# A change to a kernel

A Trainium2 kernel in Tile. Each change is traced through the code before it is run; then its result is given, and at the end why.

## The inputs

From the reference program:

~~~python
D_MODEL = 1024
BATCH = 1
SEQ = 512
DEPTH = 4
N_MIXERS = 3
D_FF = 4 * D_MODEL
Q_BLOCK = 128
ROPE_BASE = 10000.0
EPS = 1e-6
NEG_INF = -1e30
MLA_HEADS = 8
MLA_Q_RANK = 256
MLA_KV_RANK = 128
MLA_NOPE = 128
MLA_ROPE = 64
MLA_V = 128
SB_HEADS = 16
SB_HEAD_DIM = D_MODEL // SB_HEADS
RET_HEADS = 4
RET_KEY_DIM = D_MODEL // RET_HEADS
RET_VAL_DIM = 2 * D_MODEL // RET_HEADS
RET_CHUNK = 128
N_MLA_LAYERS = (DEPTH + 2) // 3
N_SB_LAYERS = (DEPTH + 1) // 3
N_RET_LAYERS = DEPTH // 3
kernel_name = "hybrid_mla_stickbreak_retention_trunk"
_drawn_inputs = setup_inputs
def setup_inputs(seed: int = 0) -> dict:
    key = jax.random.key(seed)
    ks = jax.random.split(key, 24)
    def dense(k, shape, fan_in, gain=1.0):
        return jax.random.normal(k, shape, jnp.float32) * (gain * fan_in ** -0.5)
    def gains(k, shape):
        return 1.0 + 0.05 * jax.random.normal(k, shape, jnp.float32)
    hk = RET_HEADS * RET_KEY_DIM
    hv = RET_HEADS * RET_VAL_DIM
    return {
        "x": jax.random.normal(ks[0], (BATCH, SEQ, D_MODEL), jnp.float32),
        "c": jax.random.normal(ks[1], (BATCH, D_MODEL), jnp.float32),
        "positions": jnp.broadcast_to(jnp.arange(SEQ, dtype=jnp.int32), (BATCH, SEQ)),
        "ada_w": dense(ks[2], (DEPTH, D_MODEL, 6 * D_MODEL), D_MODEL, 0.5),
        "ada_b": 0.01 * jax.random.normal(ks[3], (DEPTH, 6 * D_MODEL), jnp.float32),
        "norm_g": gains(ks[4], (DEPTH, 4, D_MODEL)),
        "ffn_w1": dense(ks[5], (DEPTH, D_MODEL, D_FF), D_MODEL),
        "ffn_w2": dense(ks[6], (DEPTH, D_FF, D_MODEL), D_FF),
        "mla_w_in": dense(ks[7], (N_MLA_LAYERS, D_MODEL, MLA_Q_RANK + MLA_KV_RANK + MLA_ROPE), D_MODEL),
        "mla_q_norm": gains(ks[8], (N_MLA_LAYERS, MLA_Q_RANK)),
        "mla_kv_norm": gains(ks[9], (N_MLA_LAYERS, MLA_KV_RANK)),
        "mla_w_q_up": dense(ks[10], (N_MLA_LAYERS, MLA_Q_RANK, MLA_HEADS * (MLA_NOPE + MLA_ROPE)), MLA_Q_RANK),
        "mla_w_kv_up": dense(ks[11], (N_MLA_LAYERS, MLA_KV_RANK, MLA_HEADS * (MLA_NOPE + MLA_V)), MLA_KV_RANK),
        "mla_w_out": dense(ks[12], (N_MLA_LAYERS, MLA_HEADS * MLA_V, D_MODEL), MLA_HEADS * MLA_V),
        "sb_w_in": dense(ks[13], (N_SB_LAYERS, D_MODEL, 3 * SB_HEADS * SB_HEAD_DIM), D_MODEL),
        "sb_w_out": dense(ks[14], (N_SB_LAYERS, SB_HEADS * SB_HEAD_DIM, D_MODEL), SB_HEADS * SB_HEAD_DIM),
        "ret_w_in": dense(ks[15], (N_RET_LAYERS, D_MODEL, 2 * hk + 2 * hv), D_MODEL),
        "ret_gn_g": gains(ks[16], (N_RET_LAYERS, hv)),
        "ret_w_out": dense(ks[17], (N_RET_LAYERS, hv, D_MODEL), hv),
    }
def setup_inputs(seed=0):
    import zlib
    import numpy as np
    out = dict(_drawn_inputs(seed))
    spreads = {}
    factors = {'mla_q_norm': 7.699, 'ret_gn_g': 4.521}
    for name, (base, spread) in spreads.items():
        noise = np.random.default_rng([zlib.crc32(name.encode()), seed]).standard_normal(out[name].shape)
        drawn = base * np.exp(spread * noise) if base else spread * noise
        out[name] = __import__('jax').numpy.asarray(drawn.astype(out[name].dtype))
    for name, factor in factors.items():
        out[name] = (out[name] * factor).astype(out[name].dtype)
    return out
~~~

## The kernel

This version passes the check below.

~~~python
from contextlib import ExitStack
import concourse.bass as bass
import concourse.tile as tile
from concourse import mybir
from concourse.masks import make_identity
from concourse._compat import with_exitstack
F32 = mybir.dt.float32
F32R = mybir.dt.float32r
I32 = mybir.dt.int32
AF = mybir.ActivationFunctionType
ALU = mybir.AluOpType
P = 128
S = 512
D = 1024
TB = S // P
KB = D // P
DFF = 4 * D
EPS = 1e-6
NEG = -1e30
MIXERS = ("mla", "sb", "ret", "mla")
MLA_SCALE = float(192.0 ** -0.5)
SB_SCALE = 0.125
NU = 52
INV_2PI = 0.15915494309189535
MAGIC = 12582912.0
TWO_PI = (6.28125, 0.0019350051879882812, 3.019916050561733e-07)
PI_LO = 3.1415925
class Trunk:
    def __init__(self, ctx, tc, ins, out, mixers):
        self.tc, self.nc = tc, tc.nc
        self.out, self.mixers = out, mixers
        self.__dict__.update({"d_" + k: v for k, v in ins.items()})
        pool = lambda name, bufs, **kw: ctx.enter_context(tc.tile_pool(name=name, bufs=bufs, **kw))
        self.cp = pool("const", 1)
        self.upool = pool("u", NU)
        self.rawp = pool("raw", 4)
        self.whp = pool("wh", 5)
        self.wlp = pool("wl", 5)
        self.rowp = pool("rows", 1)
        self.gp = pool("gains", 1)
        self.dp = pool("spill", 1, space=bass.MemoryType.DRAM)
        self.adap = pool("ada", 2)
        self.stp = pool("st", 12)
        self.ropep = pool("rope", 1)
        self.psp = {"acc": pool("ps4", 4, space=bass.MemoryType.PSUM)}
        self.psp["mmp"] = self.psp["trp"] = pool("psm", 4, space=bass.MemoryType.PSUM)
    def u(self, dtype=F32, name="u"):
        return self.upool.tile([P, 512], dtype, tag="u", name=name)
    def st(self, n, name="st"):
        return self.stp.tile([P, 8], F32, tag="st", name=name)[:, 0:n]
    def bank(self, name):
        return self.psp[name].tile([P, 512], F32, tag="ps", name=name)
    def acc(self):
        return self.bank("acc")
    def mmp(self):
        return self.bank("mmp")
    def trp(self):
        return self.bank("trp")
    def split(self, hi, lo, src):
        self.nc.scalar.copy(hi, src)
        self.nc.vector.tensor_sub(lo, src, hi.bitcast(F32))
    def mm3(self, ps, l, r, start, stop):
        mm = self.nc.tensor.matmul
        first = mm(ps, l[0], r[0], start=start, stop=False)
        mm(ps, l[0], r[1], start=False, stop=False)
        mm(ps, l[1], r[0], start=False, stop=stop)
        return first
    def load_w(self, src, shape, gain=None):
        a, b = shape
        raw = self.rawp.tile([P, 1024], F32, tag="raw", name="raw")
        rv = raw[:, 0:a * b].rearrange("p (a b) -> p a b", a=a)
        self.nc.sync.dma_start(out=rv, in_=src)
        hi = self.whp.tile([P, 1024], F32R, tag="wh", name="wh")
        lo = self.wlp.tile([P, 1024], F32R, tag="wl", name="wl")
        hv = hi[:, 0:a * b].rearrange("p (a b) -> p a b", a=a)
        lv = lo[:, 0:a * b].rearrange("p (a b) -> p a b", a=a)
        if gain is None:
            self.split(hi[:, 0:a * b], lo[:, 0:a * b], raw[:, 0:a * b])
        else:
            for i in range(a):
                self.nc.scalar.activation(hv[:, i], rv[:, i], AF.Copy, scale=gain[:, i:i + 1])
                self.nc.vector.scalar_tensor_tensor(
                    lv[:, i], rv[:, i], gain[:, i:i + 1], hv[:, i].bitcast(F32), ALU.mult, ALU.subtract)
        return hv, lv
    def rstd(self, ss, n_inv=1.0, ss2=None):
        w = ss.shape[-1]
        v, r = self.st(w, "var"), self.st(w, "rstd")
        if ss2 is not None:
            self.nc.gpsimd.tensor_scalar(v, ss, ss2, EPS, ALU.add, ALU.add)
        else:
            self.nc.gpsimd.tensor_scalar(v, ss, n_inv, EPS, ALU.mult, ALU.add)
        self.nc.gpsimd.tensor_tensor(r, v, self.mhalf[:, 0:w], ALU.pow)
        return r
    def sumsq(self, src, acc_out, scale=1.0):
        junk = self.junkp.tile([P, 512], F32, tag="junk", name="junk")
        self.nc.scalar.activation(junk[:, 0:src.shape[-1]], src, AF.Square, scale=scale, accum_out=acc_out)
    def setup(self, ctx):
        nc, cp = self.nc, self.cp
        self.junkp = ctx.enter_context(self.tc.tile_pool(name="junk", bufs=1))
        cT = cp.tile([P, KB], F32, name="cT")
        nc.sync.dma_start(out=cT, in_=self.d_c.rearrange("o (kb p) -> p (o kb)", p=P))
        pos_i = cp.tile([P, TB], I32, name="pos_i")
        nc.sync.dma_start(out=pos_i, in_=self.d_positions.rearrange("o (tb p) -> p (o tb)", p=P))
        self.freq = cp.tile([P, 4], F32, name="freq")
        nc.sync.dma_start(out=self.freq, in_=self.d_freq)
        self.ident = cp.tile([P, P], F32, name="ident")
        make_identity(nc, self.ident)
        self.onesf = cp.tile([P, P], F32, name="onesf")
        nc.vector.memset(self.onesf, 1.0)
        self.ones = cp.tile([P, P], F32R, name="ones")
        nc.vector.tensor_copy(self.ones, self.onesf)
        self.mhalf = cp.tile([P, 8], F32, name="mhalf")
        nc.vector.memset(self.mhalf, -0.5)
        csg = cp.tile([P, KB], F32, name="csg")
        nc.scalar.activation(csg, cT, AF.Sigmoid)
        self.cond = cp.tile([P, KB], F32, name="cond")
        nc.vector.tensor_mul(self.cond, cT, csg)
        self.binit, self.nbias = [], 0
        for i in range(2):
            b = cp.tile([P, 512], F32, name=f"binit{i}")
            nc.gpsimd.memset(b, 0.0)
            self.binit.append(b)
        self.posc = cp.tile([P, TB], F32, name="posc")
        nc.vector.tensor_copy(self.posc, pos_i)
        self.mask = cp.tile([P, 512], F32, name="mask")
        nc.gpsimd.memset(self.mask, 0.0)
        nc.gpsimd.affine_select(out=self.mask[:, 384:512], in_=self.mask[:, 384:512], pattern=[[-1, P]],
                                compare_op=ALU.is_ge, fill=NEG, base=0, channel_multiplier=1)
        self.smask = cp.tile([P, P], F32, name="smask")
        nc.gpsimd.memset(self.smask, 0.0)
        nc.gpsimd.affine_select(out=self.smask, in_=self.smask, pattern=[[-1, P]],
                                compare_op=ALU.is_ge, fill=NEG, base=-1, channel_multiplier=1)
    def load_x(self):
        xv = self.d_x.rearrange("o (tb p) d -> p (o tb) d", p=P)
        self.xd = None
        self.x = [[self.u(name="x") for _ in (0, 1)] for _ in range(TB)]
        for tb in range(TB):
            for k in (0, 1):
                self.nc.sync.dma_start(out=self.x[tb][k], in_=xv[:, tb, k * 512:k * 512 + 512])
    def spill_x(self):
        if self.xd is None:
            self.xd = []
            return
        self.xd = [[self.dp.tile([P, 512], F32, tag=f"x{tb}{k}", name=f"x{tb}{k}") for k in (0, 1)]
                   for tb in range(TB)]
        for tb in range(TB):
            for k in (0, 1):
                self.nc.sync.dma_start(out=self.xd[tb][k], in_=self.x[tb][k])
        self.x = None
    def reload_x(self, after):
        self.x = [[self.u(name="x") for _ in (0, 1)] for _ in range(TB)]
        xv = self.d_x.rearrange("o (tb p) d -> p (o tb) d", p=P)
        for tb in range(TB):
            for k in (0, 1):
                src = self.xd[tb][k] if self.xd else xv[:, tb, k * 512:k * 512 + 512]
                self.after(self.nc.sync.dma_start(out=self.x[tb][k], in_=src), after)
    def after(self, ins, first):
        self.tc.add_manual_dep(ins.ins, first.ins.name, mybir.DependencyInfo(
            mybir.DependencyClass.NoSync, mybir.DependencyReason.SCHED_ONLY), reason="room on chip")
    def ada_group(self, l, col, finish, n_pe=0):
        nc = self.nc
        b = self.binit[self.nbias % 2]
        self.nbias += 1
        nc.sync.dma_start(out=b[0:1, :], in_=self.d_ada_b[l:l + 1, col:col + 512])
        w = self.d_ada_w[l].rearrange("(kb p) n -> p kb n", p=P)
        a = self.adap.tile([P, 512], F32, tag="acc", name="adaacc")
        ps = self.trp() if n_pe else None
        n_dve = KB - n_pe
        for c in range(4):
            raw = self.rawp.tile([P, 1024], F32, tag="raw", name="adaraw")
            rv = raw.rearrange("p (a b) -> p a b", a=2)
            nc.sync.dma_start(out=rv, in_=w[:, 2 * c:2 * c + 2, col:col + 512])
            for i in range(2):
                kb = 2 * c + i
                if kb < n_dve:
                    nc.vector.scalar_tensor_tensor(
                        a, rv[:, i], self.cond[:, kb:kb + 1], b if kb == 0 else a, ALU.mult, ALU.add)
                else:
                    cb = self.condb[:, kb * P - 512:kb * P - 384]
                    nc.tensor.matmul(ps, cb, rv[:, i], start=kb == n_dve, stop=False)
            if c < 3:
                yield
        hi = self.adap.tile([P, 512], F32R, tag="ahi", name="ahi", bufs=1)
        lo = self.adap.tile([P, 512], F32R, tag="alo", name="alo", bufs=1)
        self.split(hi, lo, a)
        ps = ps or self.trp()
        nc.tensor.matmul(ps, self.ones, hi, start=n_pe == 0, stop=False)
        nc.tensor.matmul(ps, self.ones, lo, start=False, stop=True)
        finish(ps)
    ROWS = {"S": 1, "sh": 0, "G": 2}
    def row_finish(self, name, l, part, half, ps, dst, parts):
        nc = self.nc
        if name == "sh":
            nc.scalar.copy(dst, ps[0:parts])
            return
        i = 2 * part + (name == "G")
        g = self.gp.tile([P, 512], F32, tag="g", name="grow")[0:parts]
        src = self.d_norm_g[l, i:i + 1, half * 512:half * 512 + 512]
        nc.sync.dma_start(out=g, in_=src.broadcast_to([parts, 512]))
        if name == "S":
            nc.vector.scalar_tensor_tensor(dst, ps[0:parts], 1.0, g, ALU.add, ALU.mult)
        else:
            nc.vector.tensor_mul(dst, ps[0:parts], g)
    def new_row(self, name):
        return self.rowp.tile([P, D], F32, tag=name, name="row" + name)
    def ada_direct(self, l, part, names, rows, n_pe):
        for name in names:
            rows[name] = self.new_row(name)
            for half in (0, 1):
                cols = slice(half * 512, half * 512 + 512)
                for _ in self.ada_group(l, (3 * part + self.ROWS[name]) * D + half * 512, lambda ps: self.row_finish(
                        name, l, part, half, ps, rows[name][:, cols], P), n_pe):
                    pass
    def ada_steps(self, l, parts, n_pe=0):
        parked = {p: {n: self.dp.tile([1, D], F32, tag=f"row{l}{p}{n}", name=f"row{l}{p}{n}") for n in self.ROWS}
                  for p in parts}
        def go():
            for p in parts:
                for name in ("S", "sh", "G"):
                    for half in (0, 1):
                        cols = slice(half * 512, half * 512 + 512)
                        t = self.gp.tile([P, 512], F32, tag="ro", name="rowout")[0:1]
                        yield from self.ada_group(l, (3 * p + self.ROWS[name]) * D + half * 512,
                                                  lambda ps: self.row_finish(name, l, p, half, ps, t, 1), n_pe)
                        self.nc.sync.dma_start(out=parked[p][name][:, cols], in_=t)
                        yield
        return parked, go()
    def load_rows(self, parked, names, rows):
        for n in names:
            rows[n] = self.new_row(n)
            self.nc.sync.dma_start(out=rows[n], in_=parked[n].broadcast_to([P, D]))
    def new_h(self):
        self.h = [(self.u(F32R, "hh"), self.u(F32R, "hl")) for _ in range(KB)]
    def pre_norm_tb(self, rows, tb):
        nc = self.nc
        if tb == 0:
            self.new_h()
        xs = self.x[tb]
        ss = self.st(2, "ssx")
        xg = []
        for k in (0, 1):
            self.sumsq(xs[k], ss[:, k:k + 1], scale=1.0 / 32.0)
            t = self.u(name="xg")
            nc.vector.tensor_mul(t, xs[k], rows["S"][:, k * 512:k * 512 + 512])
            xg.append(t)
        r = self.rstd(ss[:, 0:1], ss2=ss[:, 1:2])
        for k in (0, 1):
            nc.vector.scalar_tensor_tensor(
                xg[k], xg[k], r, rows["sh"][:, k * 512:k * 512 + 512], ALU.mult, ALU.add)
            ps = self.trp()
            for j in range(4):
                nc.tensor.transpose(ps[:, j * P:j * P + P], xg[k][:, j * P:j * P + P], self.ident)
            for j in range(4):
                hh, hl = self.h[4 * k + j]
                self.split(hh[:, tb * P:tb * P + P], hl[:, tb * P:tb * P + P], ps[:, j * P:j * P + P])
    def y_half(self, G, tb, half, ps, ypart, st):
        nc = self.nc
        g = G[:, half * 512:half * 512 + 512]
        if ypart is None:
            self.sumsq(ps, st[:, half:half + 1], scale=1.0 / 32.0)
            yg = self.u(name="yg")
            nc.vector.tensor_mul(yg, ps, g)
        else:
            yg = ypart
            nc.vector.tensor_add(yg, ps, yg)
            self.sumsq(yg, st[:, half:half + 1], scale=1.0 / 32.0)
            nc.vector.tensor_mul(yg, yg, g)
        return yg
    def post_norm_tb(self, tb, ygs, st):
        r = self.rstd(st[:, 0:1], ss2=st[:, 1:2])
        for k in (0, 1):
            x = self.x[tb][k]
            self.nc.vector.scalar_tensor_tensor(x, ygs[k], r, x, ALU.mult, ALU.add)
    def out_proj(self, G, lhs, wsrc, nkb, ypart, tail, gain=None, reload=False):
        before, each = tail
        before()
        ygs = [[None, None] for _ in range(TB)]
        sts = [self.st(2, "ssy") for _ in range(TB)]
        for half in (0, 1):
            accs = [self.acc() for _ in range(TB)]
            tail_kb = 8 if half == 1 else 0
            for kb in range(0, nkb - tail_kb, 2):
                w = self.load_w(wsrc(kb, half), (2, 512), None if gain is None else gain[:, kb:kb + 2])
                for i in (0, 1):
                    l = lhs(kb + i)
                    for tb in range(TB):
                        sl = slice(tb * P, tb * P + P)
                        first = self.mm3(accs[tb], (l[0][:, sl], l[1][:, sl]), (w[0][:, i], w[1][:, i]),
                                         kb + i == 0, kb + i == nkb - 1)
                        if reload and kb == nkb - 6 and tb == 0:
                            reload = self.reload_x(first)
            if half == 0:
                for tb in range(TB):
                    ygs[tb][0] = self.y_half(G, tb, 0, accs[tb], ypart and ypart[tb][0], sts[tb])
            else:
                ws = [self.load_w(wsrc(kb, half), (2, 512), None if gain is None else gain[:, kb:kb + 2]) for kb in range(nkb - tail_kb, nkb, 2)]
                for tb in range(TB):
                    sl = slice(tb * P, tb * P + P)
                    for kb in range(nkb - tail_kb, nkb):
                        w = ws[(kb - nkb + tail_kb) // 2]
                        i = kb % 2
                        l = lhs(kb)
                        self.mm3(accs[tb], (l[0][:, sl], l[1][:, sl]), (w[0][:, i], w[1][:, i]),
                                 kb == 0, kb == nkb - 1)
                    ygs[tb][1] = self.y_half(G, tb, 1, accs[tb], ypart and ypart[tb][1], sts[tb])
                    self.post_norm_tb(tb, ygs[tb], sts[tb])
                    each(tb)
    def ffn(self, l, rows, tail, bg, tables):
        nc = self.nc
        w1 = self.d_ffn_w1[l].rearrange("(kb p) f -> p kb f", p=P)
        w2 = self.d_ffn_w2[l].rearrange("(fb p) n -> p fb n", p=P)
        h = self.h
        ypart = None
        for q in range(4):
            h1 = []
            def ffn1(fb, w, parts):
                if len(h1) <= fb:
                    h1.append((self.u(F32R, "h1h"), self.u(F32R, "h1l")))
                hh, hl = h1[fb]
                for sl in parts:
                    n = sl.stop - sl.start
                    ps = self.mmp()[:, 0:n]
                    for kb in range(KB):
                        self.mm3(ps, (w[0][:, kb], w[1][:, kb]), (h[kb][0][:, sl], h[kb][1][:, sl]),
                                 kb == 0, kb == KB - 1)
                    r = self.u(name="relu")[:, 0:n]
                    nc.scalar.activation(r, ps, AF.Relu)
                    nc.vector.tensor_mul(r, ps, r)
                    self.split(hh[:, sl], hl[:, sl], r)
            def wq(fb):
                f0 = (8 * q + fb) * P
                w = self.load_w(w1[:, :, f0:f0 + P], (KB, P))
                next(bg, None)
                return w
            fb = 0
            if q == 0:
                ws = [wq(i) for i in range(4)]
                for sl in (slice(0, 256), slice(256, 512)):
                    for i in range(4):
                        ffn1(i, ws[i], [sl])
                fb = 4
            while fb < 8:
                ffn1(fb, wq(fb), [slice(0, 512)])
                fb += 1
                if q == 1 and fb == 4:
                    tables()
            src = lambda kb, half: w2[:, 8 * q + kb:8 * q + kb + 2, half * 512:half * 512 + 512]
            if q < 3:
                if q == 0:
                    ypart = [[None, None] for _ in range(TB)]
                for half in (0, 1):
                    accs = [self.acc() for _ in range(TB)]
                    for kb in range(0, 8, 2):
                        w = self.load_w(src(kb, half), (2, 512))
                        next(bg, None)
                        for i in (0, 1):
                            for tb in range(TB):
                                sl = slice(tb * P, tb * P + P)
                                self.mm3(accs[tb], (h1[kb + i][0][:, sl], h1[kb + i][1][:, sl]),
                                         (w[0][:, i], w[1][:, i]), kb + i == 0, kb + i == 7)
                    for tb in range(TB):
                        if q == 0:
                            ypart[tb][half] = self.u(name="y")
                            nc.scalar.copy(ypart[tb][half], accs[tb])
                        else:
                            nc.vector.tensor_add(ypart[tb][half], accs[tb], ypart[tb][half])
            else:
                self.out_proj(rows["G"], lambda kb: h1[kb], src, 8, ypart, tail)
    def sincos(self, a, n, sin_out, cos_out):
        nc = self.nc
        g = nc.vector
        k, t = (self.u(name="ropet")[:, 0:n] for _ in range(2))
        for unit in (4096.0, 1.0):
            g.tensor_scalar(k, a, INV_2PI / unit, MAGIC, ALU.mult, ALU.add)
            g.tensor_scalar(k, k, -MAGIC, None, ALU.add)
            for c in TWO_PI:
                g.tensor_scalar(t, k, -c * unit, None, ALU.mult)
                nc.vector.tensor_add(a, a, t)
        g.tensor_scalar(a, a, PI_LO, -PI_LO, ALU.min, ALU.max)
        nc.scalar.activation(sin_out, a, AF.Sin)
        nc.scalar.activation(t, a, AF.Sin, scale=0.5)
        nc.vector.tensor_mul(t, t, t)
        g.tensor_scalar(cos_out, t, -2.0, 1.0, ALU.mult, ALU.add)
    def rope_T(self, col):
        nc = self.nc
        pi = self.u(I32, "posi")
        nc.sync.dma_start(out=pi, in_=self.d_positions.broadcast_to([P, S]))
        a = self.u(name="angle")
        nc.vector.tensor_copy(a, pi)
        nc.vector.tensor_scalar(a, a, self.freq[:, col:col + 1], None, ALU.mult)
        self.sn = self.ropep.tile([P, S], F32, tag="sinT", name="sinT")
        self.cs = self.ropep.tile([P, S], F32, tag="cosT", name="cosT")
        self.sincos(a, S, self.sn, self.cs)
    def ret_tables(self):
        self.rope_T(1)
    def mla_tables(self):
        nc = self.nc
        self.rope_T(0)
        nc.vector.tensor_scalar(self.sn, self.sn, self.freq[:, 2:3], None, ALU.mult)
        frow = self.ropep.tile([P, 32], F32, tag="frow", name="frow")
        nc.sync.dma_start(out=frow, in_=self.d_freq_row.broadcast_to([P, 32]))
        self.snk = self.ropep.tile([P, TB, 64], F32, tag="snk", name="snk")
        self.csk = self.ropep.tile([P, TB, 64], F32, tag="csk", name="csk")
        a, sk, ck = (self.u(name="ropek")[:, 0:128] for _ in range(3))
        for tb in range(TB):
            nc.vector.tensor_scalar(a[:, tb * 32:tb * 32 + 32], frow, self.posc[:, tb:tb + 1], None, ALU.mult)
        self.sincos(a, 128, sk, ck)
        skv, ckv = (t.rearrange("p (t c) -> p t c", t=TB) for t in (sk, ck))
        for o, sign in ((0, -1.0), (32, 1.0)):
            nc.vector.tensor_scalar(self.snk[:, :, o:o + 32], skv, sign, None, ALU.mult)
            nc.vector.tensor_scalar(self.csk[:, :, o:o + 32], ckv, 1.0, None, ALU.mult)
    def mla(self, j, rows, tail, bg, begin):
        nc = self.nc
        h = self.h
        w_in = self.d_mla_w_in[j].rearrange("(kb p) n -> p kb n", p=P)
        wi = [self.load_w(w_in[:, 2 * c:2 * c + 2, :], (2, 448)) for c in range(4)]
        gq = self.ropep.tile([P, 2], F32, tag="gq", name="gq")
        nc.sync.dma_start(out=gq, in_=self.d_mla_q_norm[j].rearrange("(kb p) -> p kb", p=P))
        gkv = self.ropep.tile([P, 1], F32, tag="gkv", name="gkv")
        nc.sync.dma_start(out=gkv, in_=self.d_mla_kv_norm[j].rearrange("(p o) -> p o", o=1))
        sn, cs = self.sn, self.cs
        begin()
        lat = [self.u(name="lat") for _ in range(TB)]
        for tb in range(TB):
            sl = slice(tb * P, tb * P + P)
            ps = self.acc()
            for kb in range(KB):
                w = wi[kb // 2]
                i = kb % 2
                self.mm3(ps[:, 0:448], (h[kb][0][:, sl], h[kb][1][:, sl]), (w[0][:, i], w[1][:, i]),
                         kb == 0, kb == KB - 1)
            sq, skv_ = self.st(1, "ssq"), self.st(1, "sskv")
            self.sumsq(ps[:, 0:256], sq, 1.0 / 16.0)
            self.sumsq(ps[:, 256:384], skv_)
            rq, rkv = self.rstd(sq), self.rstd(skv_, 1.0 / 128.0)
            l = lat[tb]
            nc.vector.tensor_scalar(l[:, 0:256], ps[:, 0:256], rq, None, ALU.mult)
            nc.vector.tensor_scalar(l[:, 256:384], ps[:, 256:384], rkv, None, ALU.mult)
            t = self.junkp.tile([P, 64], F32, tag="kpe", name="kpe")
            kp = ps[:, 384:448]
            swap = kp.rearrange("p (a c) -> p a c", a=2)[:, ::-1, :]
            nc.vector.tensor_mul(t.rearrange("p (a c) -> p a c", a=2), swap,
                                 self.snk[:, tb].rearrange("p (a c) -> p a c", a=2))
            nc.vector.tensor_mul(l[:, 384:448], kp, self.csk[:, tb])
            nc.vector.tensor_add(l[:, 448:512], l[:, 384:448], t)
            nc.vector.tensor_add(l[:, 384:448], l[:, 384:448], t)
        latT = [None] * 4
        for b in (2, 0, 1, 3):
            ps = self.trp()
            for tb in range(TB):
                nc.tensor.transpose(ps[:, tb * P:tb * P + P], lat[tb][:, b * P:b * P + P], self.ident)
            latT[b] = (self.u(F32R, "lath"), self.u(F32R, "latl"))
            self.split(latT[b][0], latT[b][1], ps)
        qT, kvT, kpT = latT[0:2], latT[2], latT[3]
        wq = self.d_mla_w_q_up[j].rearrange("(kb p) n -> p kb n", p=P)
        wkv = self.d_mla_w_kv_up[j].rearrange("p (o n) -> p o n", o=1)
        H = [{} for _ in range(8)]
        grp, pair = {}, {}
        def A(hd):
            s, e = H[hd], hd % 2
            if hd % 4 == 0:
                wk = self.load_w(wkv[:, :, hd * 256:hd * 256 + 1024], (1, 1024), gain=gkv)
                grp["wk"] = [w[:, 0].rearrange("p (h t c) -> p h t c", h=4, t=2) for w in wk]
                grp["V"] = []
            wk = grp["wk"]
            psk = self.mmp()
            self.mm3(psk, (wk[0][:, hd % 4, 0], wk[1][:, hd % 4, 0]), kvT, True, True)
            s["k"] = (self.u(F32R, "knh"), self.u(F32R, "knl"))
            self.split(s["k"][0], s["k"][1], psk)
            if e == 0:
                pair["w"], pe, sw = self.load_wq(wq[:, :, hd * 192:hd * 192 + 384], gq)
                ps1, ps2 = self.mmp(), self.mmp()
                for ps, x in ((ps1, pe), (ps2, sw)):
                    for kb in (0, 1):
                        self.mm3(ps, (x[0][:, kb], x[1][:, kb]), qT[kb], kb == 0, kb == 1)
                t1, t2 = self.u(name="qpe1"), self.u(name="qpe2")
                nc.vector.tensor_mul(t1, ps1, cs)
                nc.vector.tensor_mul(t2, ps2, sn)
                nc.vector.tensor_add(t1, t1, t2)
                for i in (0, 1):
                    t = self.u(F32R, "qpe")
                    own, other = (slice(0, 64), slice(64, 128)) if i == 0 else (slice(64, 128), slice(0, 64))
                    nc.scalar.copy(t[own], t1[own])
                    nc.vector.tensor_sub(t[other], t1[own], t[own].bitcast(F32))
                    H[hd + i]["qp"] = t
            wv = pair["w"]
            psq = self.mmp()
            for kb in (0, 1):
                self.mm3(psq, (wv[0][:, kb, e], wv[1][:, kb, e]), qT[kb], kb == 0, kb == 1)
            s["q"] = (self.u(F32R, "qnh"), self.u(F32R, "qnl"))
            self.split(s["q"][0], s["q"][1], psq)
            if hd % 4 == 0:
                for tb in range(TB):
                    sl = slice(tb * P, tb * P + P)
                    ps = self.mmp()
                    self.mm3(ps, (kvT[0][:, sl], kvT[1][:, sl]), (wk[0][:, :, 1], wk[1][:, :, 1]), True, True)
                    v = (self.u(F32R, "vh"), self.u(F32R, "vl"))
                    self.split(v[0], v[1], ps)
                    grp["V"].append(v)
            s["V"] = [tuple(x[:, hd % 4 * P:hd % 4 * P + P] for x in v) for v in grp["V"]]
        def B(hd):
            s = H[hd]
            s["rows"], s["z"] = self.softmax_rows(s["q"], s["k"], s["qp"], kpT)
        def B2(hd):
            s = H[hd]
            r = self.st(4, "rz")
            nc.vector.reciprocal(r, s["z"])
            for qb, e in enumerate(s["rows"]):
                nc.vector.tensor_scalar(e, e, r[:, qb:qb + 1], None, ALU.mult)
        def C1(hd):
            H[hd]["pT"] = self.to_T(H[hd]["rows"])
        def C2(hd):
            s = H[hd]
            ps = self.mmp()
            self.av(ps, s["V"], s["pT"])
            s["o"] = self.u(name="oT")
            nc.scalar.copy(s["o"], ps)
        self.pipeline(8, A, B, B2, C1, C2, bg)
        wo = self.d_mla_w_out[j].rearrange("(kb p) n -> p kb n", p=P)
        self.proj_out_T([s["o"] for s in H], wo, rows, tail)
    def pipeline(self, n, A, B, B2, C1, C2, bg):
        A(0)
        for t in range(n + 2):
            if 1 <= t <= n:
                B2(t - 1)
            if t < n:
                B(t)
            if t + 1 < n:
                A(t + 1)
            if t >= 2:
                C2(t - 2)
            if 1 <= t <= n:
                C1(t - 1)
            for _ in range(3):
                next(bg, None)
        for _ in bg:
            pass
    def load_wq(self, src, gain):
        nc = self.nc
        raw = self.rawp.tile([P, 1024], F32, tag="raw", name="raw")
        rv = raw[:, 0:768].rearrange("p (k h c) -> p k h c", k=2, h=2)
        nc.sync.dma_start(out=raw[:, 0:768].rearrange("p (k c) -> p k c", k=2), in_=src)
        parts = [self.whp.tile([P, 1024], F32R, tag="wh", name="wh"),
                 self.wlp.tile([P, 1024], F32R, tag="wl", name="wl")]
        views = [t.rearrange("p (k c) -> p k c", k=2) for t in parts]
        for k in (0, 1):
            g = gain[:, k:k + 1]
            for c0, c1, o0, o1 in ((0, P, 0, 256), (P, 192, 256, 384)):
                hi, lo = (v[:, k, o0:o1].rearrange("p (h c) -> p h c", h=2) for v in views)
                nc.scalar.activation(hi, rv[:, k, :, c0:c1], AF.Copy, scale=g)
                nc.vector.scalar_tensor_tensor(lo, rv[:, k, :, c0:c1], g, hi.bitcast(F32), ALU.mult, ALU.subtract)
            for v in views:
                a = v[:, k, 256:384].rearrange("p (h t c) -> p h t c", h=2, t=2)
                b = v[:, k, 384:512].rearrange("p (h t c) -> p h t c", h=2, t=2)
                for t in (0, 1):
                    nc.gpsimd.tensor_scalar(b[:, :, t], a[:, :, 1 - t].bitcast(F32), 1.0, None, ALU.mult)
        return ([v[:, :, 0:256].rearrange("p k (h c) -> p k h c", h=2) for v in views],
                [v[:, :, 256:384] for v in views], [v[:, :, 384:512] for v in views])
    def proj_out_T(self, oT, wo, rows, tail, gain=None):
        parts = {}
        def lhs(kb):
            if kb not in parts:
                parts[kb] = (self.u(F32R, "oh"), self.u(F32R, "ol"))
                self.split(parts[kb][0], parts[kb][1], oT[kb])
            return parts[kb]
        self.out_proj(rows["G"], lhs, lambda kb, half: wo[:, kb:kb + 2, half * 512:half * 512 + 512],
                      len(oT), None, tail, gain, reload=True)
    def softmax_rows(self, qn, kn, qp, kpT):
        nc = self.nc
        mm = nc.tensor.matmul
        rows = []
        m, z = self.st(4, "max"), self.st(4, "sum")
        for qb in range(TB):
            n = (qb + 1) * P
            sl = slice(qb * P, qb * P + P)
            ps = self.acc()[:, 0:n]
            self.mm3(ps, (qn[0][:, sl], qn[1][:, sl]), (kn[0][:, 0:n], kn[1][:, 0:n]), True, False)
            mm(ps, qp[:, sl], kpT[0][:, 0:n], start=False, stop=False)
            mm(ps, qp[:, sl], kpT[1][:, 0:n], start=False, stop=True)
            if qb == 0:
                t = self.u(name="probs")
                e = t[:, 0:P]
            elif qb == 1:
                e = t[:, P:3 * P]
            else:
                e = self.u(name="probs")[:, 0:n]
            nc.vector.tensor_tensor_reduce(e, ps, self.mask[:, 384 - qb * P:512], 1.0, NEG, ALU.add, ALU.max,
                                           m[:, qb:qb + 1])
            rows.append(e)
        nc.gpsimd.tensor_scalar(m, m, -MLA_SCALE, None, ALU.mult)
        for qb, e in enumerate(rows):
            nc.scalar.activation(e, e, AF.Exp, bias=m[:, qb:qb + 1], scale=MLA_SCALE, accum_out=z[:, qb:qb + 1])
        return rows, z
    def to_T(self, rows):
        nc = self.nc
        out = []
        for g in (0, 1):
            banks = []
            for kbs in ([0, 1],) if g == 0 else ([0, 1], [2, 3]):
                ps = self.trp()
                off, spans = 0, []
                for kb in kbs:
                    start = off
                    for qb in (2 * g, 2 * g + 1):
                        if qb >= kb:
                            nc.tensor.transpose(ps[:, off:off + P], rows[qb][:, kb * P:kb * P + P], self.ident)
                            off += P
                    spans.append((start, off))
                hi, lo = self.u(F32R, "pTh"), self.u(F32R, "pTl")
                self.split(hi[:, 0:off], lo[:, 0:off], ps[:, 0:off])
                for a, b in spans:
                    banks.append((hi[:, a:b], lo[:, a:b], 256 * (g + 1) - (b - a)))
            out.append(banks)
        return out
    def av(self, ps, V, pT):
        mm = self.nc.tensor.matmul
        for banks in pT:
            calls = []
            for kb, (hi, lo, q0) in enumerate(banks):
                n = hi.shape[-1]
                o = ps[:, q0:q0 + n]
                calls.append([(o, V[kb][0], hi), (o, V[kb][0], lo), (o, V[kb][1], hi)])
            full = [c for cs_ in calls if cs_[0][2].shape[-1] == 256 for c in cs_]
            part = [c for cs_ in calls if cs_[0][2].shape[-1] != 256 for c in cs_]
            order = full[:1] + part + full[1:]
            for i, (o, l, r) in enumerate(order):
                mm(o, l, r, start=i == 0, stop=i == len(order) - 1)
    def sb(self, j, rows_, tail, bg, begin):
        nc = self.nc
        mm = nc.tensor.matmul
        h = self.h
        w = self.d_sb_w_in[j].rearrange("(kb p) n -> p kb n", p=P)
        lo_, hi_ = slice(0, 64), slice(64, 128)
        wv, V, vs = {}, {}, {}
        Q, K, O = {}, {}, {}
        def v_piece(g, tb):
            if tb == 0:
                wv[g] = [self.load_w(w[:, 4 * c:4 * c + 4, 2 * D + g * 256:2 * D + g * 256 + 256], (4, 256))
                         for c in (0, 1)]
                V[g] = [(self.u(F32R, "vh"), self.u(F32R, "vl")) for _ in range(2)]
                vs[g] = []
            sl = slice(tb * P, tb * P + P)
            ps = self.mmp()[:, 0:256]
            for kb in range(KB):
                c, i = kb // 4, kb % 4
                self.mm3(ps, (h[kb][0][:, sl], h[kb][1][:, sl]), (wv[g][c][0][:, i], wv[g][c][1][:, i]),
                         kb == 0, kb == KB - 1)
            cols = slice(256 * (tb % 2), 256 * (tb % 2) + 256)
            v = tuple(x[:, cols] for x in V[g][tb // 2])
            self.split(v[0], v[1], ps)
            vs[g].append(v)
        def proj(p, off):
            wc = self.load_w(w[:, :, off + p * P:off + p * P + P], (KB, P))
            ps = self.mmp()
            for kb in range(KB):
                self.mm3(ps, (wc[0][:, kb], wc[1][:, kb]), h[kb], kb == 0, kb == KB - 1)
            return ps
        def q_piece(p):
            q = proj(p, 0)
            for e in (0, 1):
                own, other = (lo_, hi_) if e == 0 else (hi_, lo_)
                t = self.u(F32R, "qst")
                nc.scalar.copy(t[own], q[own])
                nc.vector.tensor_sub(t[other], q[own], t[own].bitcast(F32))
                Q[2 * p + e] = t
        def k_piece(p):
            k = proj(p, D)
            klo = self.u(F32R, "klo")
            for e in (0, 1):
                own, other = (lo_, hi_) if e == 0 else (hi_, lo_)
                t = self.u(F32R, "kst")
                nc.scalar.copy(t[own], k[own])
                nc.scalar.copy(t[other], k[own])
                nc.vector.tensor_sub(klo[own], k[own], t[own].bitcast(F32))
                K[2 * p + e] = (t, klo)
        def A(hd):
            if hd == 0:
                for tb in range(TB):
                    v_piece(0, tb)
                begin()
                q_piece(0)
                k_piece(0)
            else:
                p = (hd + 1) // 2
                if p < 8:
                    q_piece(p) if hd % 2 == 1 else k_piece(p)
                g = (hd + 3) // 4
                if g < 4:
                    v_piece(g, (hd + 3) % 4)
        rows = {}
        def B(hd):
            own = lo_ if hd % 2 == 0 else hi_
            q, (k, klo) = Q[hd], K[hd]
            banks = [self.acc() for _ in range(3)]
            for qb in range(TB):
                n = (qb + 1) * P
                sl = slice(qb * P, qb * P + P)
                ps = (banks[0][:, 0:P], banks[0][:, P:3 * P], banks[1][:, 0:n], banks[2][:, 0:n])[qb]
                mm(ps, q[:, sl], k[:, 0:n], start=True, stop=False)
                mm(ps, q[own, sl], klo[own, 0:n], start=False, stop=True)
                nc.vector.tensor_add(ps[:, n - P:n], ps[:, n - P:n], self.smask)
            rows[hd] = []
            for bank, wd in zip(banks, (384, 384, 512)):
                u, b = self.u(name="u"), self.u(name="b")
                nc.scalar.activation(u[:, 0:wd], bank[:, 0:wd], AF.Sigmoid, scale=-SB_SCALE)
                nc.scalar.activation(b[:, 0:wd], bank[:, 0:wd], AF.Sigmoid, scale=SB_SCALE)
                rows[hd] += [(u[:, 0:P], b[:, 0:P]), (u[:, P:384], b[:, P:384])] if len(rows[hd]) == 0 else \
                    [(u[:, 0:wd], b[:, 0:wd])]
        def B2(hd):
            for uv, bv in rows[hd]:
                m = uv.shape[-1]
                rv = uv[:, ::-1]
                nc.vector.tensor_tensor_scan(rv, rv, rv, 1.0, ALU.mult, ALU.bypass)
                nc.vector.tensor_mul(bv[:, 0:m - 1], bv[:, 0:m - 1], uv[:, 1:m])
            rows[hd] = [bv for _, bv in rows[hd]]
        pT = {}
        def C1(hd):
            pT[hd] = self.to_T(rows.pop(hd))
        def C2(hd):
            ps = self.mmp()
            c = hd % 4 * 64
            self.av(ps[0:64], [tuple(x[:, c:c + 64] for x in v) for v in vs[hd // 4]], pT.pop(hd))
            if hd % 2 == 0:
                O[hd // 2] = self.u(name="oT")
            nc.scalar.copy(O[hd // 2][lo_ if hd % 2 == 0 else hi_], ps[0:64])
        self.pipeline(16, A, B, B2, C1, C2, bg)
        wo = self.d_sb_w_out[j].rearrange("(kb p) n -> p kb n", p=P)
        self.proj_out_T([O[p] for p in range(8)], wo, rows_, tail)
    def ret(self, j, rows, tail, bg, begin):
        nc = self.nc
        h = self.h
        w = self.d_ret_w_in[j].rearrange("(kb p) n -> p kb n", p=P)
        gn = self.ropep.tile([P, 16], F32, tag="gn", name="gn")
        nc.sync.dma_start(out=gn, in_=self.d_ret_gn_g[j].rearrange("(vb p) -> p vb", p=P))
        sn, cs = self.sn, self.cs
        oT = []
        def tok_proj(col, evac):
            ws = [self.load_w(w[:, 2 * c:2 * c + 2, col:col + 512], (2, 512)) for c in range(4)]
            for tb in range(TB):
                sl = slice(tb * P, tb * P + P)
                ps = self.acc()
                for kb in range(KB):
                    wc = ws[kb // 2]
                    self.mm3(ps, (h[kb][0][:, sl], h[kb][1][:, sl]), (wc[0][:, kb % 2], wc[1][:, kb % 2]),
                             kb == 0, kb == KB - 1)
                evac(ps)
        def values(hd):
            V = []
            def ev(ps):
                V.append((self.u(F32R, "vh"), self.u(F32R, "vl")))
                self.split(V[-1][0], V[-1][1], ps)
            tok_proj(2 * D + hd * 512, ev)
            return V
        def gates(hd):
            sg = []
            def ev(ps):
                t = self.u(name="sg")
                nc.scalar.activation(t, ps, AF.Sigmoid)
                nc.vector.tensor_mul(t, ps, t)
                sg.append(t)
            tok_proj(4 * D + hd * 512, ev)
            return sg
        def rotated(hd, off):
            pss = []
            for half in (0, 1):
                c0 = off + hd * 256 + half * P
                wc = self.load_w(w[:, :, c0:c0 + P], (KB, P))
                ps = self.mmp()
                for kb in range(KB):
                    self.mm3(ps, (wc[0][:, kb], wc[1][:, kb]), h[kb], kb == 0, kb == KB - 1)
                pss.append(ps)
            t = [self.u(name="rt") for _ in range(4)]
            nc.vector.tensor_mul(t[0], pss[0], cs)
            nc.vector.tensor_mul(t[2], pss[0], sn)
            nc.vector.tensor_mul(t[1], pss[1], sn)
            nc.vector.tensor_mul(t[3], pss[1], cs)
            nc.vector.tensor_sub(t[0], t[0], t[1])
            nc.vector.tensor_add(t[2], t[2], t[3])
            out = []
            for r in (t[0], t[2]):
                out.append((self.u(F32R, "rh"), self.u(F32R, "rl")))
                self.split(out[-1][0], out[-1][1], r)
            return out
        def decayed(hd, q, k):
            tabs = [self.u(name="dec")[:, 0:384], self.u(name="dec")]
            nc.sync.dma_start(out=tabs[0], in_=self.d_decay[hd, :, 0:384])
            nc.sync.dma_start(out=tabs[1], in_=self.d_decay[hd, :, 384:896])
            sc = {}
            for g in (0, 1):
                for jbs in ([0, 1],) if g == 0 else ([0, 1], [2, 3]):
                    ps = self.acc()
                    off = 0
                    for jb in jbs:
                        i0 = max(256 * g, jb * P)
                        n = 256 * (g + 1) - i0
                        js = slice(jb * P, jb * P + P)
                        for d in (0, 1):
                            self.mm3(ps[:, off:off + n], (k[d][0][:, js], k[d][1][:, js]),
                                     (q[d][0][:, i0:i0 + n], q[d][1][:, i0:i0 + n]), d == 0, d == 1)
                        sc[jb, g] = (off, i0)
                        off += n
                    t = self.u(name="sct")
                    nc.vector.tensor_mul(t[:, 0:off], ps[:, 0:off], tabs[off == 512])
                    parts = (self.u(F32R, "sch"), self.u(F32R, "scl"))
                    self.split(parts[0][:, 0:off], parts[1][:, 0:off], t[:, 0:off])
                    for jb in jbs:
                        sc[jb, g] += parts
            return sc
        def mix(sc, V, sg):
            og = []
            for ib in range(TB):
                ps = self.acc()
                for jb in range(ib + 1):
                    off, i0, sh, sl = sc[jb, ib // 2]
                    a = off + ib * P - i0
                    self.mm3(ps, (sh[:, a:a + P], sl[:, a:a + P]), V[jb], jb == 0, jb == ib)
                ss = self.st(1, "sso")
                self.sumsq(ps, ss)
                r = self.rstd(ss, 1.0 / 512.0)
                nc.vector.scalar_tensor_tensor(sg[ib], ps, r, sg[ib], ALU.mult, ALU.mult)
                og.append(sg[ib])
            return og
        def turned(og):
            for vb in range(4):
                ps = self.trp()
                for tb in range(TB):
                    nc.tensor.transpose(ps[:, tb * P:tb * P + P], og[tb][:, vb * P:vb * P + P], self.ident)
                o = self.u(name="oT")
                nc.scalar.copy(o, ps)
                oT.append(o)
        og = None
        for hd in range(4):
            V = values(hd) if hd == 0 else None
            if hd == 0:
                begin()
            q = rotated(hd, 0)
            if og:
                turned(og)
            k = rotated(hd, D)
            if V is None:
                V = values(hd)
            sc = decayed(hd, q, k)
            sg = gates(hd)
            og = mix(sc, V, sg)
            for _ in range(6):
                next(bg, None)
        turned(og)
        for _ in bg:
            pass
        wo = self.d_ret_w_out[j].rearrange("(kb p) n -> p kb n", p=P)
        self.proj_out_T(oT, wo, rows, tail, gain=gn)
    def run(self, ctx):
        nc = self.nc
        self.setup(ctx)
        mixers = self.mixers
        kinds = {"mla": self.mla, "sb": self.sb, "ret": self.ret}
        tables = {"mla": self.mla_tables, "sb": lambda: None, "ret": self.ret_tables}
        self.condb = self.u(name="condb")
        for i in range(4):
            nc.vector.tensor_scalar(self.condb[:, i * P:i * P + P], self.onesf, self.cond[:, 4 + i:5 + i], None, ALU.mult)
        tables[mixers[0]]()
        rows = {}
        self.ada_direct(0, 0, ["S"], rows, 4)
        self.load_x()
        self.ada_direct(0, 0, ["sh"], rows, 4)
        for tb in range(TB):
            self.pre_norm_tb(rows, tb)
        begin = lambda: (self.spill_x(), self.ada_direct(0, 0, ["G"], rows, 4))
        seen = {}
        parked, bg = self.ada_steps(0, (1,), 3)
        for l, kind in enumerate(mixers):
            j = seen[kind] = seen.get(kind, -1) + 1
            frows = {}
            def to_ffn(tb):
                self.pre_norm_tb(frows, tb)
            kinds[kind](j, rows, (lambda p=parked[1], r=frows: self.load_rows(p, ["S", "sh"], r), to_ffn), bg, begin)
            self.load_rows(parked[1], ["G"], frows)
            if l + 1 == len(mixers):
                ov = self.out.rearrange("o (tb p) d -> p (o tb) d", p=P)
                def done(tb):
                    for k in (0, 1):
                        nc.sync.dma_start(out=ov[:, tb, k * 512:k * 512 + 512], in_=self.x[tb][k])
                self.ffn(l, frows, (lambda: None, done), iter(()), lambda: None)
                break
            parked, bg = self.ada_steps(l + 1, (0, 1))
            arows = {}
            def to_mixer(tb):
                self.pre_norm_tb(arows, tb)
            self.ffn(l, frows, (lambda p=parked[0], r=arows: self.load_rows(p, ["S", "sh"], r), to_mixer), bg,
                     tables[mixers[l + 1]])
            rows, bg = arows, iter(())
            begin = lambda p=parked[0], r=arows: (self.spill_x(), self.load_rows(p, ["G"], r))
@with_exitstack
def trunk_kernel(ctx: ExitStack, tc: tile.TileContext, ins, out, mixers=MIXERS):
    Trunk(ctx, tc, ins, out, mixers).run(ctx)
def shape_constants():
    import numpy as np
    def inv_freq(dim):
        return np.power(10000.0, -np.arange(0, dim, 2) / dim).astype(np.float32)
    f64, f256 = inv_freq(64), inv_freq(256)
    freq = np.zeros((128, 4), np.float32)
    freq[:, 0] = np.tile(f64, 4)
    freq[:, 1] = f256
    freq[:, 2] = np.tile(np.repeat(np.array([-1.0, 1.0], np.float32), 32), 2)
    diff = np.arange(512)[None, :] - np.arange(128)[:, None]
    decay = np.zeros((4, 128, 896), np.float32)
    for hd in range(4):
        t = np.where(diff >= 0, (1.0 - 2.0 ** (-5.0 - hd)) ** np.maximum(diff, 0) / 16.0, 0.0).astype(np.float32)
        decay[hd] = np.concatenate([t[:, 0:256], t[:, 0:128], t[:, 256:512], t[:, 128:384]], axis=1)
    return {"freq": freq, "freq_row": f64[None, :], "decay": decay}
_INS = ['x', 'c', 'positions', 'ada_w', 'ada_b', 'norm_g', 'ffn_w1', 'ffn_w2', 'mla_w_in', 'mla_q_norm',
        'mla_kv_norm', 'mla_w_q_up', 'mla_w_kv_up', 'mla_w_out', 'sb_w_in', 'sb_w_out', 'ret_w_in', 'ret_gn_g',
        'ret_w_out']
_OUTS = [((1, 512, 1024), 'float32')]
def kernel(**inputs):
    import numpy as _np
    import concourse.bacc as _bacc
    import concourse.tile as _tile
    from concourse import mybir as _mybir
    from concourse.bass_utils import run_bass_kernel_spmd as _run
    nc = _bacc.Bacc("TRN2", target_bir_lowering=False, num_devices=1)
    arrays, args = {}, {}
    given = {name: _np.ascontiguousarray(inputs[name]) for name in _INS}
    given.update(shape_constants())
    for name, a in given.items():
        arrays[f"in_{name}_dram"] = a
        args[name] = nc.dram_tensor(f"in_{name}_dram", a.shape, _mybir.dt.from_np(a.dtype), kind="ExternalInput").ap()
    outs = []
    for i, (shape, dtype) in enumerate(_OUTS):
        dt = _mybir.dt.from_np(_np.dtype(dtype))
        outs.append(nc.dram_tensor(f"out_{i}_dram", shape, dt, kind="ExternalOutput").ap())
    with _tile.TileContext(nc) as tc:
        trunk_kernel(tc, args, outs[0])
    r = _run(nc, [arrays], core_ids=[0])
    got = tuple(r.results[0][f"out_{i}_dram"] for i in range(len(_OUTS)))
    return got[0]
~~~

## The check

Each version is built for the chip and then run in the instruction-level simulator with its race detector on. The run must end, and the outputs must be finite and agree with the reference within bounds. A version can fail by a data race, a semaphore race, a deadlock, NaN or inf, wrong values, a read of memory that it has not written, or a refusal by the build. The simulator fills memory that was never written with NaN and refuses most reads of bytes that still belong to an earlier tile. Tile gives a tile its slot at its first write; tiles of one tag take their slots in the order in which the code first writes them, while other ready work may be reordered; a deadlock over slots is found when the kernel is built.

## Change 1, to the kernel above

~~~diff
--- before.py
+++ after.py
@@ -42,8 +42,8 @@
         self.adap = pool("ada", 2)
         self.stp = pool("st", 12)
         self.ropep = pool("rope", 1)
-        self.psp = {"acc": pool("ps4", 4, space=bass.MemoryType.PSUM)}
-        self.psp["mmp"] = self.psp["trp"] = pool("psm", 4, space=bass.MemoryType.PSUM)
+        self.psp = {"acc": pool("ps4", 3, space=bass.MemoryType.PSUM)}
+        self.psp["mmp"] = self.psp["trp"] = pool("psm", 5, space=bass.MemoryType.PSUM)
     def u(self, dtype=F32, name="u"):
         return self.upool.tile([P, 512], dtype, tag="u", name=name)
     def st(self, n, name="st"):
~~~

### Trace

1. The diff has one hunk with two altered lines.
 - `pool("ps4", 4, ...)` becomes `pool("ps4", 3, ...)`. Tag `ps` in that pool serves every `self.acc()`.
 - `pool("psm", 4, ...)` becomes `pool("psm", 5, ...)`. Its tag `ps` serves `mmp()` and `trp()`.
 - No shape, index or instruction changes.

2. Space: does PSUM still fit? Each tile is `[P, 512]` F32, so 2048 bytes per partition, one bank. 3 + 5 = 8 banks of 2 KiB, 16 KiB, which equals the eight banks the Trainium skill's PSUM page gives per partition. This closes; no refusal over space.

3. The pool with five slots: could `mmp`/`trp` users suffer? Each use asks for banks in the same order as before, with one more slot. `A` in `mla` holds `ps1, ps2` and then takes `psq`. More slots add no wait, so this closes.

4. Users of `acc` that need at most three at once.
 - `sb`'s `B`: `banks = [self.acc() for _ in range(3)]` fits three exactly. The next head waits for the Sigmoid reads of the earlier banks, and those need only `u` tiles.
 - `softmax_rows`: one bank per `qb`, freed by `tensor_tensor_reduce`.
 - `tok_proj`, `decayed`, `mix` and the latent loop in `mla`: one bank per trip, finished before the next trip's first write.
 These close as less overlap only.

5. Users that open four: `accs = [self.acc() for _ in range(TB)]` with TB = 4, in `ffn` (q < 3) and `out_proj`. Slots come at first write, so at kb 0, i 0 the matmuls of tb 0, 1, 2 take the three slots and `accs[3]` needs a fourth. It must wait until one of `accs[0]`, `accs[1]` or `accs[2]` is released, after its last matmul and its evacuation. Is that a cycle by itself? The tb 3 matmul is later in code than nothing that `accs[0]` needs as data. Other ready work may be reordered, so the matmuls of tb 0..2 for later kb can pass it. What decides is whether the weights for all kb can be resident while tb 3 has used none.

6. `ffn`, q < 3: `for kb in range(0, 8, 2)` calls `load_w` four times. Each takes one `wh` and one `wl` slot of five. All four pairs fit unreleased, so `accs[0]` can reach kb + i = 7, be copied out, and give its bank to tb 3. Background groups take `raw` tiles, not `wh` or `wl`. No necessary cycle from these slots, if the scheduler does let the later matmuls pass; a strictly held order would stop already here.

7. `out_proj` from `mla` and `sb`: `len(oT)` is 8, so half 0 again uses four weight pairs. In half 1, `tail_kb = 8` makes the first loop empty, and the tail has tb outermost: in code order each accumulator finishes before the next starts. No cycle from these slots.

8. `out_proj` from `ret`: `turned` appends 4 tiles for each of 4 heads, so `oT` has 16 and nkb = 16. Half 0 has `tail_kb = 0` and `range(0, 16, 2)`: eight `load_w` calls, kb 0, 2, 4, 6, 8, 10, 12, 14, against `self.whp = pool("wh", 5)` and `self.wlp = pool("wl", 5)`.
 - `accs[0]` finishes only with `kb + i == nkb - 1`, that is 15, from the eighth pair.
 - The first five pairs fill all five slots. The sixth (kb 10) must take the slot of an earlier weight of that tag, and every loaded pair here is still unread by tb 3.
 - The pair for kb 0 is read by `self.mm3(accs[tb], ...)` for tb = 3, so it is not released before that matmul runs.
 - That matmul needs a `ps4` slot, held by `accs[0]`, `accs[1]` or `accs[2]`, none of which finishes without kb 10.
 The cycle is closed: bank, weight slot, bank. With four banks tb 3 ran at kb 0 and freed the pair. Reordering cannot help, since each edge is a data or slot dependency.

9. Half 1 of the same call: the first loop covers kb 0..7 with four pairs, then `ws` loads four more for kb 8..15. `accs[0]` needs all eight pairs while tb 3 has read none of the first four. Five slots again cannot hold them, so the same cycle would appear there.

10. Is the path taken? `MIXERS = ("mla", "sb", "ret", "mla")` includes `ret` as layer 2, and its call ends in `self.proj_out_T(oT, wo, rows, tail, gain=gn)`. The gain branch uses the same `wh`/`wl` tags. Nothing gives unordered access or altered arithmetic, so races and wrong values do not come first. The forecast is a slot deadlock found while the kernel is built, certain in `ret`'s output projection at the latest.

Verdict before the run: it deadlocks (chance of passing: 2 in 100).

### Result

The version deadlocked.

~~~text
DeadlockException: Deadlock detected!
Tile grow_15269 (needed by I-15270, InstDMACopy from kernel.py::199) is waiting for a slot of tag 'g' of pool 'gains' (bufs=1); all of that tag's slots are held by grow_14871.
Tile rowG_14813 (needed by I-14814, InstDMACopy from kernel.py::231) is waiting for a slot of tag 'G' of pool 'rows' (bufs=1); all of that tag's slots are held by rowG_11743.
Tile wh_14183 (needed by I-14185, InstActivation from kernel.py::81) is waiting for a slot of tag 'wh' (without tag= or offset=, a tile's tag is its name) of pool 'wh' (bufs=5); all of that tag's slots are held by wh_13983, wh_14023, wh_14063, wh_14103, wh_14143.
Tile raw_14369 (needed by I-14370, InstDMACopy from kernel.py::72) is waiting for a slot of tag 'raw' (without tag= or offset=, a tile's tag is its name) of pool 'raw' (bufs=4); all of that tag's slots are held by raw_14181, raw_14237, raw_14277, raw_14337.
Tile acc_13980 (needed by I-14002, InstMatmult from kernel.py::64) is waiting for a slot of tag 'ps' of pool 'ps4' (bufs=3); all of that tag's slots are held by acc_13977, acc_13978, acc_13979.
If the tiles on a line above must be live at the same time, raise bufs= for their tag or give some of them another tag.
  line 932, in kernel: with _tile.TileContext(nc) as tc:
~~~

## Trying a fix

Step 8 found this: acc_13980 is tb 3's accumulator, shut out by acc_13977 to acc_13979; wh_14183 is the sixth weight, behind five held. A repair must supply a fourth open bank. The enlarged `psm` pool has one; `ffn` opens four likewise.

~~~diff
--- before.py
+++ after.py
@@ -278,5 +278,5 @@
         sts = [self.st(2, "ssy") for _ in range(TB)]
         for half in (0, 1):
-            accs = [self.acc() for _ in range(TB)]
+            accs = [self.acc() for _ in range(TB - 1)] + [self.mmp()]
             tail_kb = 8 if half == 1 else 0
             for kb in range(0, nkb - tail_kb, 2):
@@ -350,5 +350,5 @@
                     ypart = [[None, None] for _ in range(TB)]
                 for half in (0, 1):
-                    accs = [self.acc() for _ in range(TB)]
+                    accs = [self.acc() for _ in range(TB - 1)] + [self.mmp()]
                     for kb in range(0, 8, 2):
                         w = self.load_w(src(kb, half), (2, 512))
~~~

Three `ps4` banks plus one `psm` bank let tb 3 run at kb 0, so each weight pair is released before the sixth is needed. PSUM stays at eight banks. The new risk is pressure on `psm`: the accumulator leaves four slots for `ffn1`, `pre_norm_tb` and the background groups, the count they had in the passing version. First writes of that tag follow code order, so no later tile can shut the accumulator out. A pass is very likely. Chance of passing: 94 in 100.

The patched version passed the check.

The pass confirms that a fourth open bank breaks the slot cycle. The try's "A repair must supply a fourth open bank" is too strong: `wh` and `wl` slots for all eight pairs of `ret`'s projection, if SBUF had the room, would also break it; that was not tried. The patch cures the fault for the check, though the patched version was not run on a chip. It keeps the 3 and 5 split and gives up the extra `psm` slot while `accs[3]` is open. The `ffn` hunk was not tested alone, so its need is not proven: the failing build had already ordered the `ffn` loops of the layers before `ret`.

## Why change 1 failed

The deciding rule, from the code and the message: accumulators open together across a weight loop need a slot each, unless the weight slots hold every pair that one accumulator needs to close.

Before the change, four `ps4` slots met the four accumulators of `out_proj` and `ffn`. Tb 3 could run at kb 0, so each weight pair was released as the loop went on, however many pairs the call loaded.

On a chip. The build stops while the instructions are being ordered, so no program exists and nothing reaches a chip.

The trace in hindsight. Step 8 decided it, and its arithmetic holds.

Step 4 is false in "finished before the next trip's first write": nothing orders that; up to three trips may hold banks at once, and slot reuse supplies the wait. Its conclusion stands. Step 5 is false in "later in code than nothing that `accs[0]` needs": tb 3 at kb 0 follows tb 0's first matmul and the first weight load.

Steps 5 and 6 left reordering open; the result settles that the build got through the earlier four-pair uses and stopped in `ret`. Step 9's half-1 cycle was never reached; the patched version lacks it, since `accs` is built anew in each half with a `psm` bank for tb 3.

To carry over. When a pool of accumulators loses a slot, count those opened together across a weight loop; if they exceed the slots, check at every call's trip count whether the weight slots hold all the pairs one accumulator needs to close.
